# A change to a kernel

A Trainium2 kernel in Tile. Each change is traced through the code before it is run; then its result is given, and at the end why.

## The inputs

From the reference program:

~~~python
D_MODEL = 1024
BATCH = 1
SEQ = 512
DEPTH = 1
DEC_BATCH = 8
DEC_SEQ = 8
PAST_LEN = 4096
PAGE_SIZE = 128
HEAD_DIM = 64
D_RWKV = D_MODEL // 2
N_RWKV_HEADS = D_RWKV // HEAD_DIM
D_CONV = D_MODEL // 4
CONV_WIDTH = 31
D_XATTN = D_MODEL // 4
N_XATTN_HEADS = 4
XATTN_HEAD_DIM = D_XATTN // N_XATTN_HEADS
N_MEM = 256
LORA_DECAY = 64
LORA_A = 64
LORA_G = 160
D_SHIFT = 3 * D_RWKV + LORA_DECAY + LORA_A + LORA_G
N_BRANCH = 3
D_IN = D_SHIFT + 2 * D_CONV + D_XATTN + N_BRANCH * D_MODEL
D_FF = 2816
RMS_EPS = 1e-6
LN_EPS = 1e-5
GN_EPS = 64e-5
kernel_name = 'hybrid_rwkv7_conformer_conv_memxattn_macaron_step'
_first_inputs = setup_inputs
_narrow_inputs = setup_inputs
~~~

The reference program's inputs, by name, type and shape:

~~~text
x_prompt: float32 [1, 512, 1024]
mem_prompt: float32 [1, 256, 1024]
x_sample: float32 [8, 8, 1024]
state_wkv: float32 [1, 8, 8, 64, 64]
state_shift: float32 [1, 8, 1824]
state_conv: float32 [1, 8, 30, 256]
cache_mem_k: float32 [1, 8, 256, 4, 64]
cache_mem_v: float32 [1, 8, 256, 4, 64]
ffn1_norm: float32 [1, 1024]
ffn1_w_up: float32 [1, 1024, 5632]
ffn1_w_down: float32 [1, 2816, 1024]
mix_norm: float32 [1, 1024]
w_in: float32 [1, 1024, 5664]
mu_shift: float32 [1, 1824]
w0: float32 [1, 512]
w_decay_up: float32 [1, 64, 512]
a0: float32 [1, 512]
w_a_up: float32 [1, 64, 512]
w_g_up: float32 [1, 160, 512]
k_k: float32 [1, 512]
k_a: float32 [1, 512]
r_k: float32 [1, 8, 64]
gn_g: float32 [1, 512]
gn_b: float32 [1, 512]
w_rwkv_out: float32 [1, 512, 1024]
glu_b: float32 [1, 512]
conv_w: float32 [1, 31, 256]
conv_b: float32 [1, 256]
conv_ln_g: float32 [1, 256]
conv_ln_b: float32 [1, 256]
w_conv_out: float32 [1, 256, 1024]
w_mem_kv: float32 [1, 1024, 512]
w_xattn_out: float32 [1, 256, 1024]
w_o: float32 [1, 1024, 1024]
ffn2_norm: float32 [1, 1024]
ffn2_w_up: float32 [1, 1024, 5632]
ffn2_w_down: float32 [1, 2816, 1024]
final_norm: float32 [1024]
~~~

## The kernel

This version passes the check below. Parts that the changes do not touch are left out, as marked.

~~~python
from contextlib import ExitStack
import concourse.bass as bass
import concourse.tile as tile
from concourse import mybir
F32 = mybir.dt.float32
F32R = mybir.dt.float32r
AF = mybir.ActivationFunctionType
ALU = mybir.AluOpType
AX = mybir.AxisListType
PSUM = bass.MemoryType.PSUM
DRAM = bass.MemoryType.DRAM
D = 1024
SEQ = 512
NB = 8
TS = 8
N = SEQ + NB * TS
H = N // 2
FF = 2816
NF = FF // 128
FGROUPS = (6, 4, 4, 4, 4)
PLAIN = 5
NORMED = 1
ROOMS = (8, 9, 10, 11, 12, 0, 1, 2, 3, 4, 8, 9, 10, 11, 5, 6, 7, 0, 8, 9, 10, 11)
PLAN = ("A0 P0 I0 Y3 G0 P1 J0 I1 Y3 X1 J1 B0 X3 P2 I2 Y2 X2 P3 J2 X2 I3 C0 Z2 J3 B2 Z4 L0 Z2")
PADN = 8 * 65 + 8 * 9
GRP = 11
NPROB = 36
_COLS = {}
_NCOL = 0
# ... lines 30 to 34 left out
_CC = {"ident": 0, "ones": 128, "bd": 256, "cen": 384, "mp": 512, "ms": 640, "bm": 768, "eye": 776}
_NCC = 776 + GRP * 32
def _q8(t, q):
    return t.rearrange("p (b q) -> p b q", q=q)
class _Builder:
    def __init__(self, tc, a, dbg=None):
        self.tc, self.a, self.nc = tc, a, tc.nc
        self.V, self.A, self.T, self.G = tc.nc.vector, tc.nc.scalar, tc.nc.tensor, tc.nc.gpsimd
        self.dma = tc.nc.sync.dma_start
        self.store = tc.nc.sync.dma_start
        self.made, self.ya = {}, {}
        self.dbg = dbg or (lambda name, t: None)
    def par(self, name, i=0, rows=128):
        c = _COLS[name] + i
        return self.pv[:rows, c:c + 1]
    def con(self, name, w=128):
        return self.cst[:, _CC[name]:_CC[name] + w]
    def weight_pools(self, E=None, raw=0, split=0):
        self.wps, self.wqs, self.nw, self.nq = [self.wp] * 2, [self.wq] * 3, 0, 0
        if E:
            self.wps += [E(self.tc.tile_pool(name="we", bufs=raw, side="right"))] * raw
            self.wqs += [E(self.tc.tile_pool(name="wf", bufs=split, side="right"))] * split
    def wtile(self):
        self.nw += 1
        return self.wps[self.nw % len(self.wps)].tile([128, 1024], F32, name="w")
    def wparts(self):
        self.nq += 1
        return [self.wqs[self.nq % len(self.wqs)].tile([128, 512], F32R, name="w" + t) for t in "hl"]
    def wload(self, src, n, cap=512):
        w = self.wtile()[:, :n]
        self.dma(w if len(src.shape) == 2 else w.rearrange("p (j c) -> p j c", j=src.shape[1]), src)
        parts = []
        for c in range(0, n, cap):
            x = w[:, c:min(c + cap, n)]
            hl = [t[:, :x.shape[1]] for t in self.wparts()]
            self.split(hl[0], hl[1], x)
            parts.append(hl)
        return lambda i, a, b: parts[a // cap][i][:, a % cap:(b - 1) % cap + 1]
    def split(self, hi, lo, x):
        self.A.copy(hi, x)
        self.V.tensor_tensor(lo, x, hi.bitcast(F32), ALU.subtract)
    def bank(self, tag="p"):
        return self.ps[tag].tile([128, 512], F32, name=tag, tag=tag)
    def mm3(self, p, w, x, n, h, m=128):
        c = slice(h * H, (h + 1) * H)
        for k in range(n):
            self.mm3k(p, w(0, k * m, (k + 1) * m), w(1, k * m, (k + 1) * m), x[k], c, k, n)
    def mm3k(self, p, wh, wl, x, c, k, n):
        for i, (l, r) in enumerate(((wh, 0), (wh, 1), (wl, 0))):
            self.T.matmul(p, l, x[r][:, c], start=k == 0 and i == 0, stop=k == n - 1 and i == 2)
    def proj(self, src, x, n=8, m=128):
        w = self.wload(src, n * m, 512 // m * m)
        ps = []
        for h in range(2):
            p = self.bank()[:m, :H]
            self.mm3(p, w, x, n, h, m)
            ps.append((slice(h * H, (h + 1) * H), p))
        return ps
    def full(self, tag, *ops):
        for h in range(2):
            c = slice(h * H, (h + 1) * H)
            p = self.bank(tag)[:, :H]
            for i, (l, r) in enumerate(ops):
                self.T.matmul(p, l, r[:, c], start=i == 0, stop=i == len(ops) - 1)
            yield c, p
    def sums(self, tag, ops, sel, c):
        w = sel.shape[1]
        b = self.blocks(c)
        p = self.bank(tag)[:, :len(b) * w]
        for i, (o, _) in enumerate(b):
            for q, t in enumerate(ops):
                self.T.matmul(p[:, i * w:(i + 1) * w], t[:, o:o + 128], sel, start=q == 0, stop=q == len(ops) - 1)
        return p
    def spread(self, tag, r, c=slice(0, N)):
        b = self.blocks(c)
        for i0 in range(0, len(b), 4):
            d = slice(b[i0][0] + b[i0][1], b[i0:i0 + 4][-1][0] + 128)
            p = self.bank(tag)[:, :d.stop - d.start]
            for i, (o, f) in enumerate(b[i0:i0 + 4], i0):
                self.T.matmul(p[:, o + f - d.start:o + 128 - d.start], r[f:, i], self.con("ident")[f:, f:],
                              start=True, stop=True)
            yield d, p
    def heads(self, t, r):
        t = t.rearrange("p (b c) -> p b c", c=64)
        self.A.copy(t, r.unsqueeze(2).broadcast_to([128, 10, 64]))
        return t.rearrange("p (b h) c -> p b (h c)", h=2)
    @staticmethod
    def blocks(c):
        n = (c.stop - c.start) // 128
        b = [(c.start + 128 * i, 0) for i in range(n)]
        if (c.stop - c.start) % 128:
            b.append((c.stop - 128, c.start + 128 * (n + 1) - c.stop))
        return b
    def busy(self, l, r, n):
        p = self.bank()[:, :r.shape[1]]
        for _ in range(n):
            self.tc.keep_in_program_order(self.T.matmul(p, l, r, start=True, stop=True))
    def build(self):
        tc, a = self.tc, self.a
        with ExitStack() as st:
            E = st.enter_context
            cp = E(tc.tile_pool(name="cp", bufs=1))
            self.wp = E(tc.tile_pool(name="wp", bufs=2))
            self.wq = E(tc.tile_pool(name="wq", bufs=3))
            self.xp = E(tc.tile_pool(name="xp", bufs=1))
            dr = E(tc.tile_pool(name="dr", bufs=1, space=DRAM))
            self.dr2 = E(tc.tile_pool(name="dr2", bufs=2, space=DRAM))
            self.pv = cp.tile([128, _NCOL], F32, name="pv")
            self.cst = cp.tile([128, _NCC], F32, name="cst")
            self.eps = cp.tile([128, 2], F32, name="eps")
            self.omu = cp.tile([128, 15], F32, name="omu")
            self.oka = cp.tile([128, 4], F32, name="oka")
            self.d_x1 = [dr.tile([128, N], F32, name=f"d_x1{i}") for i in range(8)]
            self.d_mb = [dr.tile([128, N], F32, name=f"d_mb{i}") for i in range(8)]
            self.d_g0 = [dr.tile([128, N], F32, name=f"d_g0{i}") for i in range(8)]
            self.d_ya = [dr.tile([128, N], F32, name=f"d_ya{i}") for i in range(4)]
            self.d_w = [dr.tile([128, N], F32, name=f"d_w{i}") for i in range(4)]
            self.d_a = [dr.tile([128, N], F32, name=f"d_a{i}") for i in range(4)]
            self.d_gt = [dr.tile([128, N], F32, name=f"d_gt{i}") for i in range(4)]
            s_mem = ExitStack()
            mp = s_mem.enter_context(tc.tile_pool(name="mem", bufs=1))
            with ExitStack() as sf:
                F = sf.enter_context
                self.psum(F, p=8)
                x1p = F(tc.tile_pool(name="x1", bufs=1))
                fp = F(tc.tile_pool(name="f1", bufs=2))
                hp = F(tc.tile_pool(name="h1", bufs=1))
                self.strassen_pools(F)
                self.weight_pools(F, 2, 1)
                x = [x1p.tile([128, N], F32, name=f"x{k}") for k in range(8)]
                idle = fp.tile([128, H], F32, name="m1")[:, :128]
# ... lines 166 to 193 left out
            R = lambda name, bufs=1, st=sr: st.enter_context(tc.tile_pool(name=name, bufs=bufs, side="right"))
# ... lines 195 to 202 left out
            self.b1 = sb.enter_context(tc.tile_pool(name="b1", bufs=1))
            B = lambda name, bufs=1: sl.enter_context(tc.tile_pool(name=name, bufs=bufs))
# ... lines 205 to 209 left out
            for step in PLAN.split():
# ... lines 211 to 230 left out
                else:
                    self.conv(cv, us)
                    s_cv.close()
                    bp = sr.enter_context(tc.tile_pool(name="bp", bufs=1, side="right"))
# ... lines 235 to 241 left out
            x2p = E(tc.tile_pool(name="x2", bufs=1, side="right"))
            x = [x2p.tile([128, N], F32, name=f"x2{k}") for k in range(8)]
            fp = E(tc.tile_pool(name="f2", bufs=2, side="right"))
            with tc.tile_pool(name="mg", bufs=1) as mg, tc.tile_pool(name="mt", bufs=4) as mt:
                self.merge(x, mg, mt)
            sb.close()
            with tc.tile_pool(name="h2", bufs=1) as hp, ExitStack() as sf:
# ... lines 249 to 251 left out
    def padded(t):
        return _q8(t[:, :520], 65), _q8(t[:, 520:592], 9)
    def psum(self, E, **bufs):
        self.ps = {t: E(self.tc.tile_pool(name="ps" + t, bufs=n, space=PSUM)) for t, n in bufs.items()}
    def strassen_pools(self, F):
        self.xe = F(self.tc.tile_pool(name="xe", bufs=1))
        self.sp = F(self.tc.tile_pool(name="sp", bufs=4))
    def xg(self):
        return [[self.xp.tile([128, N], F32R, name=f"x{2 * k + i}") for i in range(2)] for k in range(8)]
    def rstd(self, fp, ss, c):
        q = self.sums("p", [ss], self.con("ones", 1), c)
        t = fp.tile([128, 5], F32, name="rt", bufs=2)[:, :q.shape[1]]
        self.V.tensor_scalar(t, q, 1.0 / D, 1e-6, ALU.mult, ALU.add)
        self.A.activation(t, t, AF.Sqrt)
        self.V.reciprocal(t, t)
        return t
    def rows(self, t, c, r=None):
        for d, p in self.spread("p", t.unsqueeze(2).broadcast_to([128, t.shape[1], 128]), c):
            if r is None:
                return p
            self.A.copy(r[:, d.start - c.start:d.stop - c.start], p)
        return r
    def sumsq(self, fp, ss, x, k, s):
        if k == 0:
            self.A.activation(ss[:, s], x[:, s], AF.Square)
        else:
            sq = fp.tile([128, N], F32, name="t1")
            self.A.activation(sq[:, s], x[:, s], AF.Square)
            self.V.tensor_tensor(ss[:, s], ss[:, s], sq[:, s], ALU.add)
    def operands(self, x, g, r, p):
        V = self.V
        t = self.sp.tile([128, 4, H], F32, name="n", bufs=NORMED)
# ... lines 284 to 286 left out
        two = lambda: self.sp.tile([128, N], F32, name="p").rearrange("p (i c) -> p i c", c=H)
        t13, t24 = two(), two()
        ops = {}
        def part(names, src):
            o = self.xe.tile([128, len(names), 2, H], F32R, name=names[0] + str(p))
            self.split(o[:, :, 0], o[:, :, 1], src)
            ops.update((n, o[:, i]) for i, n in enumerate(names))
# ... lines 294 to 301 left out
    def raws(self, wu, f):
        w = [self.wtile() for _ in range(2)]
        for m in range(2):
            self.dma(w[m], wu[2 * f + m])
        return w
    def strassen(self, fp, w, xs):
        V, A = self.V, self.A
        a11, a12, a21, a22 = (t.rearrange("p (k e c) -> p k e c", e=2, c=128)[:, :, e, :] for t in w for e in range(2))
        def total(u, v):
            s = self.sp.tile([128, N], F32, name="p")[:, :512].rearrange("p (k c) -> p k c", c=128)
            V.tensor_tensor(s, u, v, ALU.add)
            return s
        def product(p, src, b, first):
            hl = self.wparts()
            v = [t.rearrange("p (k c) -> p k c", c=128) for t in hl]
            self.split(v[0], v[1], src)
            for k in range(4):
                c = slice(128 * k, 128 * k + 128)
                for q, (l, o) in enumerate(((0, 0), (0, 1), (1, 0))):
                    self.T.matmul(p, hl[l][:, c], xs[k][b][:, o], start=first and k == 0 and q == 0,
                                  stop=k == 3 and q == 2, skip_group_check=True)
        pa, pb, pc = (self.bank()[:, :H] for _ in range(3))
        m1 = fp.tile([128, H], F32, name="m1")
        t1, t2 = (fp.tile([128, N], F32, name=n) for n in ("t1", "t2"))
# ... lines 326 to 343 left out
    def ffn(self, x, hp, fp, g, wu, wd, done, raw=None, mid=None, kv=()):
        V, A = self.V, self.A
        room = lambda s: [(self.xp if s < 8 else hp).tile([128, N], F32R, name=f"x{2 * s + i}") for i in range(2)]
        xg = self.xg()
        rn = fp.tile([128, N], F32, name="rn", bufs=1)
        c = slice(0, N)
        r = [rn[:, h * H:(h + 1) * H] for h in range(2)]
        for k in range(8):
# ... lines 352 to 355 left out
            if raw:
                if k == 0:
                    pre = [[(slice(h * H, (h + 1) * H), self.bank()[:, :H]) for h in range(2)] for _ in range(3)]
                hl = self.xe.tile([128, 2, 2, H], F32R, name=("t1", "b11")[k // 4] + str(k % 4))
# ... lines 360 to 379 left out
        def plain(f):
            t1, t2 = (fp.tile([128, N], F32, name=n) for n in ("t1", "t2"))
            for i, t in enumerate((t1, t2)):
                for (c, q), ri in zip(up(2 * f + i), r):
                    V.tensor_tensor(t[:, c], q, ri, ALU.mult)
                if i == 0:
                    A.activation(t1, t1, AF.Silu)
            return hidden(f, t1, t2)
        def down(m, h, f0):
            for c, p in self.proj(wd[m, :, f0 * 128:(f0 + len(h)) * 128], h, len(h)):
                V.scalar_tensor_tensor(x[m][:, c], p, 0.5, x[m][:, c], ALU.mult, ALU.add)
        def hidden(f, t1, t2):
            hj = room(ROOMS[f])
            V.tensor_tensor(t2, t2, t1, ALU.mult)
            self.split(hj[0], hj[1], t2)
            return hj
        first, xs = [], []
# ... lines 397 to 419 left out
        for m in range(8):
            o = self.xe.tile([128, 2, 2, H], F32R, name=("t1", "b11")[m // 4] + str(m % 4))
# ... lines 422 to 425 left out
        ss = self.sp.tile([128, N], F32, name="p")
# ... lines 427 to 453 left out
    def mem_load(self, mp):
        self.m = [self.xe.tile([128, 2, H], F32R, name=f"b22{k}")[:, :, :256] for k in range(4)]
        self.m += [self.xe.tile([128, 2, 2, H], F32R, name=f"t2{k}")[:, 0, :, :256] for k in range(4)]
        for j in range(2):
            w = self.wtile().rearrange("p (k t) -> p k t", k=4)
            self.dma(w, self.a["mem"][:, 4 * j:4 * j + 4, :])
            for k in range(4):
                t = self.m[4 * j + k]
                self.split(t[:, 0], t[:, 1], w[:, k])
        self.kv0 = mp.tile([128, 4, 256], F32, name="kv0")
    def mem_k(self):
        m = self.m
        for c in range(2):
            w = self.wload(self.a["wk"][c], 1024)
            p = self.bank()[:, :256]
            for k in range(8):
                self.mm3k(p, w(0, k * 128, (k + 1) * 128), w(1, k * 128, (k + 1) * 128), [m[k][:, 0], m[k][:, 1]],
                          slice(0, 256), k, 8)
            self.A.copy(self.kv0[:, c, :], p)
        self.dma(self.a["memk"], self.kv0[:, :2, :])
# ... lines 474 to 487 left out
    def mem_keep(self, kv):
        self.kT = kv.tile([128, 2, 2, 256], F32, name="kT")
        self.vm = kv.tile([128, 2, 256], F32, name="vm")
        self.G.memset(self.kT, 0.0)
        for h in range(2):
            o = slice(64 * h, 64 * h + 64)
            self.A.copy(self.kT[o, :, h, :], self.kv0[o, :2, :])
        self.A.copy(self.vm, self.kv0[:, 2:, :])
    def mix_norm(self, x, fp, s, r):
        if s.start == 0:
            self.xn = self.xg()
        for k in range(8):
            self.dma(self.d_x1[k][:, s], x[k][:, s])
            t = fp.tile([128, N], F32, name="t2")[:, :H]
            self.V.scalar_tensor_tensor(t, x[k][:, s], self.par("gm", k), r, ALU.mult, ALU.mult)
            self.split(self.xn[k][0][:, s], self.xn[k][1][:, s], t)
    def shifted(self, m, out, zp):
        V, A = self.V, self.A
        rows = 96 if m == 14 else 128
        p = self.proj(self.a["w14"] if m == 14 else self.a["win"][m], self.xn, 8, rows)
        self.z.reverse()
        z = self.z[0][:rows]
# ... lines 510 to 515 left out
        t = zp.tile([128, SEQ + 9 * NB], F32, name="zt")[:rows]
        A.activation(t, z[:, :SEQ + 9 * NB], AF.Copy, scale=self.par("mu", m, rows))
        om = self.omu[:rows, m:m + 1]
        V.scalar_tensor_tensor(out[:, :SEQ], z[:, 1:1 + SEQ], om, t[:, :SEQ], ALU.mult, ALU.add)
        V.scalar_tensor_tensor(_q8(out[:, SEQ:], 8), zs[:, :, 1:9], om, _q8(t[:, SEQ:], 9)[:, :, 1:9], ALU.mult, ALU.add)
    def lora(self, lp):
        a = self.a
        self.ssh = lp.tile([128, 15, NB], F32, name="ssh")
        self.sho = lp.tile([128, 15, 9], F32, name="sho")
        self.G.memset(self.sho[:, 14, :], 0.0)
        self.dma(self.ssh, a["ssh"])
        aux = lp.tile([128, 600], F32, name="aux")
        self.t11 = aux[64:96, :N].rearrange("p (h c t) -> p h c t", h=2, c=9)
        self.zz = aux[96:128, :16 * 33].rearrange("p (h c t) -> p h c t", h=2, c=8)
        self.z = [lp.tile([128, SEQ + 81], F32, name=f"z{i}") for i in range(2)]
        self.gi = lp.tile([128, PADN], F32, name="gi")
        self.st = [lp.tile([128, 128], F32, name=f"st{i}") for i in range(6)]
        self.ms = lp.tile([128, NB, 128], F32, name="ms")
        self.ax = lp.tile([128, 9, 64], F32, name="ax")
# ... lines 535 to 539 left out
        for t in self.st + [self.ms, self.ax]:
            self.G.memset(t, 0.0)
        with self.tc.tile_pool(name="lz", bufs=1) as zp:
            self.low_rank(zp)
    def low_rank(self, zp):
        V, A, T, a, b1 = self.V, self.A, self.T, self.a, self.b1
        two = lambda name, n: zp.tile([128, 2, n], F32R, name=name)
        sub = lambda o, x, hi: V.tensor_tensor(o, x, hi.bitcast(F32), ALU.subtract)
        wh, wl, gh, gl = two("wh", 512), zp.tile([128, 512], F32R, name="wl"), two("gh", 512), zp.tile(
            [128, 512], F32R, name="gl")
        xs, lg, gs = two("xs", N), two("lg", N), zp.tile([128, N], F32R, name="gs")
        x = b1.tile([128, N], F32, name="k")
        self.shifted(12, x, b1)
        A.activation(x[:64], x[:64], AF.Tanh)
        for i in range(2):
            o, q = slice(64 * i, 64 * i + 64), slice(64 - 64 * i, 128 - 64 * i)
            A.copy(xs[o, i], x[o])
            sub(xs[q, i], x[o], xs[o, i])
        x = b1.tile([128, N], F32, name="r")
        self.shifted(13, x, b1)
        A.activation(x, x, AF.Sigmoid)
        self.split(lg[:, 0], lg[:, 1], x)
        x = b1.tile([128, N], F32, name="av")[:96]
        self.shifted(14, x, b1)
        A.activation(x, x, AF.Sigmoid)
        A.copy(gs[:96], x)
        sub(gs[32:64], x[32:64], gs[32:64])
        t = b1.tile([128, 1024], F32, name="lt")
        self.dma(t, a["wda"])
        t = t.rearrange("p (i c) -> p i c", i=2)
        A.copy(wh, t)
        for i in range(2):
            o = slice(64 * i, 64 * i + 64)
            sub(wl[o], t[o, i], wh[o, i])
        t = [b1.tile([128, PADN], F32, name=n)[:, :512] for n in ("w", "g")]
        for i in range(2):
            self.dma(t[i], a["wg"][:, 512 * i:512 * i + 512])
            A.copy(gh[:, i], t[i])
        sub(gl, t[0], gh[:, 0])
        sub(gh[64:96, 1], t[1][64:96], gh[64:96, 1])
        def products(*ops):
            for h in range(2):
                c = slice(h * H, (h + 1) * H)
                p = self.bank("g")[:, :H]
                for q, (l, r) in enumerate(ops):
                    T.matmul(p, l, r[:, c], start=q == 0, stop=q == len(ops) - 1)
                yield c, p
        for j in range(4):
            ch = slice(128 * j, 128 * j + 128)
            for i, (par, out, name) in enumerate((("w0", self.d_w, "bv"), ("a0", self.d_a, ("k", "r")[j % 2]))):
                t = b1.tile([128, N], F32, name=name, bufs=2 - i)
                o = slice(64 * i, 64 * i + 64)
                for c, p in products((wh[:, i, ch], xs[:, i]), (wl[o, ch], xs[o, i])):
                    A.activation(t[:, c], p, AF.Sigmoid, bias=self.par(par, j))
                self.store(out[j], t)
            t = b1.tile([128, N], F32, name=("av", "zt")[j % 2])
            for c, p in products((gh[:, 0, ch], lg[:, 0]), (gh[:, 0, ch], lg[:, 1]), (gl[:, ch], lg[:, 0]),
                                 (gh[:96, 1, ch], gs[:96])):
                A.copy(t[:, c], p)
            self.store(self.d_gt[j], t)
    def glu(self, ap, cc):
        V, A, a = self.V, self.A, self.a
        us = []
        self.cs = [cc.tile([128, N], F32, name=f"cc{j}") for j in range(2)]
        for j in range(2):
            up = ap.tile([128, 30 + SEQ], F32, name=f"up{j}")
            ue = ap.tile([128, NB, 38], F32, name=f"ue{j}")
# ... lines 607 to 609 left out
            sg = ap.tile([128, N], F32, name="sg", bufs=2)
# ... lines 611 to 622 left out
    def conv(self, ap, us):
        V, A, a = self.V, self.A, self.a
# ... lines 625 to 635 left out
        mean = ap.tile([128, N], F32, name="sg", bufs=2)
# ... lines 637 to 639 left out
        for j in range(2):
            V.tensor_tensor(cs[j], cs[j], mean, ALU.subtract)
            sq.append(ap.tile([128, N], F32, name="sg", bufs=2))
            A.activation(sq[j], cs[j], AF.Square)
        p = self.sums("g", sq, self.con("ones", 1), slice(0, N))
        r = ap.tile([128, 5], F32, name="rt")
        A.activation(r, p, AF.Sqrt, scale=1.0 / 256, bias=self.eps[:, 1:2])
# ... lines 647 to 653 left out
    def conv_out(self, bp):
        self.cb = [[bp.tile([128, N], F32R, name=f"cb{j}{i}") for i in "hl"] for j in range(2)]
        for (hi, lo), c in zip(self.cb, self.cs):
            self.split(hi, lo, c)
    def softmax(self, ap, p, s):
        V, A = self.V, self.A
        n = p.shape[1]
        mx = ap.tile([128, 2], F32, name="mx", bufs=2)[:, :n]
        sm = ap.tile([128, 2], F32, name="sm", bufs=2)[:, :n]
        V.tensor_reduce(mx, p, op=ALU.max, axis=AX.X)
        V.tensor_scalar(mx, mx, -0.125, None, ALU.mult)
        for i in range(n):
            A.activation(s[:, i, :], p[:, i, :], AF.Exp, bias=mx[:, i:i + 1], scale=0.125, accum_out=sm[:, i:i + 1])
        V.reciprocal(sm, sm)
        return sm
    def attention(self, ap, op):
        V, A, T, a = self.V, self.A, self.T, self.a
        ident = self.con("ident")
        q = []
        for j in range(2):
            q.append(ap.tile([128, N], F32, name=f"q{j}"))
            for c, p in self.proj(a["win"][18 + j], self.xn):
                A.copy(q[j][:, c], p)
        self.oc = [[op.tile([128, N], F32R, name=f"oc{j}{i}") for i in "hl"] for j in range(2)]
        for j in range(2):
            for t in range(4):
                ps = self.bank("c").rearrange("p (h m) -> p h m", h=2)
                T.matmul(ps, q[j][:, t * 128:(t + 1) * 128], self.kT[:, j], start=True, stop=True)
                s = ap.tile([128, 2, 256], F32, name="s", bufs=2)
# ... lines 683 to 688 left out
                pt = ap.tile([128, 2, 2, 128], F32, name="pt", bufs=2)
                A.copy(pt, ps.rearrange("p (h m t) -> p h m t", h=2, m=2))
                ps = self.bank("c")[:, :256]
                ot = ap.tile([128, 128], F32, name="ot", bufs=2)
# ... lines 693 to 703 left out
        qs = ap.tile([128, 2, NB, 32], F32, name="qs")
# ... lines 705 to 711 left out
        for g in range(2):
            ps = self.bank("c")[:, :256]
            for b in range(4):
                kc = ap.tile([128, 2, 256], F32, name="kc", bufs=3)
# ... lines 716 to 718 left out
            s = ap.tile([128, 2, 256], F32, name="s", bufs=2)
# ... lines 720 to 724 left out
            pts = ap.tile([128, 256], F32, name="pts")
            A.copy(pts, ps[:, :256])
            for b in range(4):
                vc = ap.tile([128, 2, 256], F32, name="vc", bufs=3)
# ... lines 729 to 742 left out
    def gate(self, pool, n, i):
        g = pool.tile([128, N], F32, name="gate", bufs=2)
        for c, p in self.proj(self.a["win"][20 + 8 * n + i], self.xn):
            self.A.activation(g[:, c], p, AF.Sigmoid)
        return g
    def gated(self, pool, n, wname, y, i, first):
        g = self.gate(pool, n, i)
        for c, p in self.proj(self.a["w" + wname][i], y, 2):
            self.V.tensor_tensor(g[:, c], p, g[:, c], ALU.mult)
        if not first:
            m = pool.tile([128, N], F32, name="gm", bufs=1)
            self.dma(m, self.d_mb[i])
            self.V.tensor_tensor(g, g, m, ALU.add)
        self.store(self.d_mb[i], g)
    def prep(self, j):
        V, A, T, a = self.V, self.A, self.T, self.a
        b1, b2 = self.b1, self.b2[j % 2]
        con, par = self.con, self.par
        ident, bd = con("ident"), con("bd")
        tmp = lambda name, bufs=1: b1.tile([128, N], F32, name=name, bufs=bufs)
        def parts(t, o=0):
            return _q8(t[:, :SEQ], 64), _q8(t[:, SEQ:N], 8)
        k, r, v = tmp("k"), tmp("r"), tmp("v")
        sg = b1.tile([128, 640], F32, name="u1", bufs=2)[:, :N]
        self.dma(sg, self.d_w[j])
        w = b1.tile([128, PADN], F32, name="w")
        g = b1.tile([128, PADN], F32, name="g")
# ... lines 770 to 775 left out
        gc = b2.tile([128, 16], F32, name="gc")
# ... lines 777 to 780 left out
        ra = b2.tile([128, 9, 2, 64], F32, name="ra")
        kb = b1.tile([128, 9, 2, 64], F32, name="kb")
# ... lines 783 to 786 left out
        before = self.padded(g)[0][:, :, 0:64], self.padded(g)[1][:, :, 0:8]
        after = self.padded(g)[0][:, :, 1:65], self.padded(g)[1][:, :, 1:9]
        rafter = self.padded(rg)[0][:, :, 1:65], self.padded(rg)[1][:, :, 1:9]
        self.shifted(4 + j, k, b1)
        sq = b1.tile([128, 640], F32, name="u1", bufs=2)[:, :N]
        A.activation(sq, k, AF.Square, scale=par("kk", j))
        p = self.sums("g", [sq], bd[:, ::64], slice(0, N))
        rt = b1.tile([128, 10], F32, name="rt")
        A.activation(rt, p, AF.Sqrt)
        V.tensor_scalar(rt, rt, 1e-12, None, ALU.max)
        V.reciprocal(rt, rt)
        nr = b1.tile([128, 640], F32, name="u1", bufs=2)[:, :N]
        for c, p in self.spread("g", self.heads(b1.tile([128, 640], F32, name="u1", bufs=2), rt)):
            V.scalar_tensor_tensor(nr[:, c], k[:, c], par("kk", j), p, ALU.mult, ALU.mult)
        for o, x, y in zip(ra_a, parts(nr), before):
            V.scalar_tensor_tensor(o, x, -1.0, y, ALU.mult, ALU.mult)
        V.tensor_tensor(nr, nr, av, ALU.mult)
        for o, x, y in zip(kb_b, parts(nr), rafter):
            V.tensor_tensor(o, x, y, ALU.mult)
        A.activation(av, av, AF.Identity, scale=par("ka", j), bias=self.oka[:, j:j + 1])
        V.tensor_tensor(k, k, av, ALU.mult)
        for o, x, y in zip(kb_k, parts(k), rafter):
            V.tensor_tensor(o, x, y, ALU.mult)
        self.shifted(j, r, b1)
        for o, x, y in zip(ra_r, parts(r), after):
            V.tensor_tensor(o, x, y, ALU.mult)
        V.scalar_tensor_tensor(k, r, par("rk", j), k, ALU.mult, ALU.mult)
        self.shifted(8 + j, v, b1)
        bv = tmp("bv", 2)
        for c, p in self.full("g", (bd, k)):
            V.tensor_tensor(bv[:, c], p, v[:, c], ALU.mult)
        self.dbg(f"v{j}", v)
        self.dbg(f"bv{j}", bv)
        gr = b2.tile([128, 2, 9, 128], F32, name="gr")
        for c in range(0, 9, 4):
            n = min(4, 9 - c)
            m = con("mp" if c < 8 else "ms").unsqueeze(1).broadcast_to([128, n, 128])
            for h in range(2):
                o = slice(64 * h, 64 * h + 64)
                ps = self.bank("g")
                for i in range(n):
                    T.matmul(ps[:, i * 128:(i + 1) * 128], kb[o, c + i].rearrange("p a t -> p (a t)"),
                             ra[o, c + i].rearrange("p a t -> p (a t)"), start=True, stop=True)
                V.tensor_tensor(gr[:, h, c:c + n, :], ps[:, :n * 128].rearrange("p (i t) -> p i t", t=128), m, ALU.mult)
        kbt = b2.tile([128, 9, 128], F32, name="kbt")
        vu = b2.tile([128, 9, 128], F32, name="vu")
        for c in range(0, 9, 4):
            n = min(4, 9 - c)
            ps = self.bank("g")
            for i in range(n):
                T.transpose(ps[:, i * 128:(i + 1) * 128], kb[:, c + i].rearrange("p a t -> p (a t)"), ident)
            A.copy(kbt[:, c:c + n, :], ps[:, :n * 128].rearrange("p (i t) -> p i t", t=128))
            ps = self.bank("g")
            for i in range(n):
                T.transpose(ps[:64, i * 128:(i + 1) * 128], v[:, (c + i) * 64:(c + i + 1) * 64], ident)
            A.copy(vu[:64, c:c + n, :], ps[:64, :n * 128].rearrange("p (i t) -> p i t", t=128))
        self.made[j] = gr, kbt, vu, ra, gc, bv
    def chains(self, j):
        both = [self.chunks(i) for i in (j, j + 1)]
        samples = [s for i in (j, j + 1) for s in self.sample_chunk(i)]
        for step in range(24):
            for c in both:
                next(c)
            if step % 3 == 2 and samples:
                samples.pop(0)()
        for c in both:
            next(c, None)
        for i in (j, j + 1):
            self.mixed(i)
    def mixed(self, j):
        V, A, T = self.V, self.A, self.T
        con, par, b3 = self.con, self.par, self.b3
        gr, kbt, vu, ra, gc, bv = self.made[j]
        tag = "cg"[j % 2]
        sq, rs = (b3.tile([128, 640], F32, name="u2", bufs=3)[:, :N] for _ in range(2))
        for c0, c1 in ((0, 5), (5, 9)):
            c = slice(64 * c0, 64 * c1)
            p = self.bank(tag)[:, :64 * (c1 - c0)]
            T.matmul(_q8(p, 64), con("cen"), ra[:, c0:c1, 0, :], start=True, stop=True)
            A.copy(rs[:, c], p)
            A.activation(sq[:, c], rs[:, c], AF.Square)
        p = self.sums(tag, [sq], con("bd")[:, ::64], slice(0, N))
        rt = b3.tile([128, 10], F32, name="rt")
        A.activation(rt, p, AF.Sqrt, scale=1.0 / 64, bias=self.eps[:, 0:1])
        V.reciprocal(rt, rt)
        for c, p in self.spread(tag, self.heads(b3.tile([128, 640], F32, name="u2", bufs=3), rt)):
            V.tensor_tensor(rs[:, c], rs[:, c], p, ALU.mult)
        A.activation(rs, rs, AF.Identity, scale=par("gng", j), bias=par("gnb", j))
        V.tensor_tensor(rs, rs, bv, ALU.add)
        gt = b3.tile([128, N], F32, name="gt")
        self.dma(gt, self.d_gt[j])
        V.tensor_tensor(rs, gt, rs, ALU.mult)
        self.dbg(f"ya{j}", rs)
        if j < 2:
            self.store(self.d_ya[j], rs)
        else:
            self.ya[j] = self.room_ya(j)
            self.split(*self.ya[j], rs)
    def room_ya(self, j):
        return [self.b1.tile([128, 640], F32R, name=n, bufs=2)[:, :N] if n == "u1" else self.b1.tile([128, N], F32R, name=n)
                for n in (("k", "r"), ("av", "zt"), ("w", "g"), ("u1", "u1"))[j]]
    def load_ya(self):
        for j in range(2):
            t = self.wtile()[:, :N]
            self.dma(t, self.d_ya[j])
            self.ya[j] = self.room_ya(j)
            self.split(*self.ya[j], t)
    def inverse(self, j):
        V, A = self.V, self.A
        b1, gr = self.b1, self.made[j][0]
        s1 = self.dr2.tile([NPROB, 1024], F32, name="s1")
        s2 = self.dr2.tile([NPROB, 33 * 32], F32, name="s2")
        s3 = self.dr2.tile([18, 32, 33], F32, name="s3")
        np_ = 3 * NPROB
        lt = b1.tile([128, 1024], F32, name="lt")[:np_]
        tt = b1.tile([128, GRP, 32], F32, name="tt")[:np_]
        t2 = b1.tile([128, 368], F32, name="pr")[:np_, :32 * GRP].rearrange("p (t j) -> p t j", j=GRP)
# ... lines 904 to 910 left out
        sub = b1.tile([128, 11], F32, name="sub")[:np_]
# ... lines 912 to 915 left out
        for t in [*range(1, 22, 2), *range(23, 32)]:
            m = 2 if t < 22 else 1
            n, e = (t + m - 1) // 3 + 1, t + m
            pr = b1.tile([128, 368], F32, name="pr")[:np_, :n * m * e].rearrange("p (n m e) -> p n m e", n=n, m=m)
            V.tensor_tensor(pr, tt[:, :n, :e].unsqueeze(2).broadcast_to([np_, n, m, e]),
                            l3[:, t:e, :e].unsqueeze(1).broadcast_to([np_, n, m, e]), ALU.mult)
            V.tensor_reduce(tt[:, :n, t:e], pr, op=ALU.add, axis=AX.X)
            if m == 2:
                V.scalar_tensor_tensor(tt[:, :n, t + 1], tt[:, :n, t], sub[:, t // 2:t // 2 + 1], tt[:, :n, t + 1],
                                       ALU.mult, ALU.add)
        A.copy(t2, tt.rearrange("p j t -> p t j"))
        for g in range(3):
# ... lines 928 to 933 left out
    def joined(self, j):
        A, T, gr = self.A, self.T, self.made[j][0]
        t1, zz = self.t11, self.zz
        ps = self.bank("c").rearrange("p (h c t) -> p h c t", h=2, t=32)
        for h in range(2):
            for c in range(8):
                T.matmul(ps[96:128, h, c, :], gr[64:96, h, c, 96:128], t1[:, h, c, :], start=True, stop=True)
        for g in range(3):
            n = min(GRP, 32 - GRP * g)
            A.copy(zz.rearrange("p h c (j g) -> p h c g j", g=3)[:, :, :, g, :n],
                   ps[96:128, :, :, GRP * g:GRP * g + n])
        ps = self.bank("c").rearrange("p (h c t) -> p h c t", h=2, t=32)
        for h in range(2):
            for c in range(8):
                T.matmul(ps[64:96, h, c, :], zz[:, h, c, :32], gr[96:128, h, c, 96:128], start=True, stop=True)
        A.copy(gr[64:96, :, :8, 96:128], ps[64:96])
    def sides(self, j, c, ps, inter):
        T = self.T
        gr, kbt, vu, ra, gc, bv = self.made[j]
        for h in range(2):
            T.matmul(ps[64:, 64 * h:64 * h + 64], gr[:64, h, c, 64:], vu[:64, c, 64 * h:64 * h + 64],
                     start=h == 0 or not inter, stop=not inter)
        for i, (l, r) in enumerate(inter):
            T.matmul(ps[64:, :128], l, r, start=False, stop=i == len(inter) - 1)
        xs = self.b3.tile([128, 128], F32, name="xs", bufs=2)
        self.A.copy(xs[64:], ps[64:, :128])
        return xs
    def solve(self, j, c, ps, xs):
        gr, kbt, vu, ra, gc, bv = self.made[j]
        for h in range(2):
            self.T.matmul(ps[64:, 128 + 64 * h:192 + 64 * h], gr[64:, h, c, 64:], xs[64:, 64 * h:64 * h + 64],
                          start=True, stop=True)
        self.A.copy(vu[64:, c, :], ps[64:, 128:256])
    def outputs(self, j, c, ps, states):
        gr, kbt, vu, ra, gc, bv = self.made[j]
        for h in range(2):
            s = slice(64 * h, 64 * h + 64)
            self.T.matmul(ps[s, 384:448], vu[:, c, s], gr[:, h, c, :64], start=True, stop=not states)
        for i, (t, m) in enumerate(states):
            self.T.matmul(ps[:, 384 + t.start:384 + t.stop], m, ra[:, c, 0, t], start=False, stop=i == len(states) - 1)
        self.A.copy(ra[:, c, 0, :], ps[:, 384:448])
    def chunks(self, j):
        V, A, T = self.V, self.A, self.T
        gr, kbt, vu, ra, gc, bv = self.made[j]
        st = self.st[3 * (j % 2):3 * (j % 2) + 3]
        m = None
        for c in range(8):
            ps = self.bank("cg"[j % 2])
            xs = self.sides(j, c, ps, [(ra[:, c, 1, :], m)] if c else [])
            yield
            self.solve(j, c, ps, xs)
            yield
            T.matmul(ps[:, 256:384], kbt[:, c, :], vu[:, c, :], start=True, stop=True)
            mn = st[c % 3]
            if c:
                mg = self.b3.tile([128, 128], F32, name=f"mg{j % 2}")
                A.activation(mg, m, AF.Copy, scale=gc[:, c:c + 1])
            for h in range(2):
                s = slice(64 * h, 64 * h + 64)
                if c:
                    V.scalar_tensor_tensor(mn[s, s], ps[s, 256 + 64 * h:320 + 64 * h], gc[s, c:c + 1], mg[s, s],
                                           ALU.mult, ALU.add)
                else:
                    V.tensor_scalar(mn[s, s], ps[s, 256 + 64 * h:320 + 64 * h], gc[s, c:c + 1], None, ALU.mult)
            self.outputs(j, c, ps, [(slice(0, 64), m)] if c else [])
            m = mn
            yield
        for h in range(2):
            s = slice(64 * h, 64 * h + 64)
            self.store(self.a["wso"][j, s], m[s, s])
    def sample_chunk(self, j):
        V, A, T = self.V, self.A, self.T
        gr, kbt, vu, ra, gc, bv = self.made[j]
        b3, ms, ax = self.b3, self.ms, self.ax
        halves = [slice(0, 64), slice(64, 128)]
        def first():
            for s in halves:
                self.dma(ms[s, :, s], self.a["wst"][j, s])
            A.copy(_q8(ax.rearrange("p b t -> p (b t)"), 72)[:, :, :8], _q8(ra[:, 8, 1, :], 8))
            first.ps = self.bank("c")
            first.xs = self.sides(j, 8, first.ps, [(ax[:, b, :], ms[:, b, :]) for b in range(NB)])
        def second():
            self.solve(j, 8, first.ps, first.xs)
            self.outputs(j, 8, first.ps, [(slice(8 * b, 8 * b + 8), ms[:, b, :]) for b in range(NB)])
        def third():
            ps = self.bank("c").rearrange("p (b v) -> p b v", v=64)
            for s in halves:
                vx = b3.tile([128, 640], F32, name="u2", bufs=3)[:, :NB * 64].rearrange("p (b v) -> p b v", v=64)
                V.tensor_tensor(vx, vu[:, 8:9, s].broadcast_to([128, NB, 64]),
                                self.con("bm", NB).unsqueeze(2).broadcast_to([128, NB, 64]), ALU.mult)
                T.matmul(ps[s], kbt[:, 8, s], vx, start=True, stop=True)
            for s in halves:
                V.tensor_tensor(ms[s, :, s], ms[s, :, s], ps[s], ALU.add)
                V.tensor_tensor(ms[s, :, s], ms[s, :, s], gc[s, 8:16].unsqueeze(2).broadcast_to([64, NB, 64]), ALU.mult)
                self.store(self.a["wss"][j, s], ms[s, :, s])
        return first, second, third
    def merge(self, x, mg, mt):
        V, A, a = self.V, self.A, self.a
        ya = [self.ya[j] for j in range(4)]
        mh = []
        for i in range(8):
            g = mt.tile([128, N], F32, name="gate")
            self.dma(g, self.d_g0[i])
            mb = mt.tile([128, N], F32, name="mb")
            self.dma(mb, self.d_mb[i])
            mh.append([mg.tile([128, N], F32R, name=f"m{q}{i}") for q in "hl"])
            if i % 2 == 0:
                w = self.wload(a["wya"][i:i + 2].rearrange("j p c -> p j c"), 1024)
            for h in range(2):
                c = slice(h * H, (h + 1) * H)
                p = self.bank()[:, :H]
                o = i % 2 * 512
                self.mm3(p, lambda q, f, t: w(q, o + f, o + t), ya, 4, h)
                V.tensor_tensor(g[:, c], p, g[:, c], ALU.mult)
                V.tensor_tensor(g[:, c], mb[:, c], g[:, c], ALU.add)
                if i == 7:
                    self.split(mh[i][0][:, c], mh[i][1][:, c], g[:, c])
            if i < 7:
                self.split(mh[i][0], mh[i][1], g)
        for m in range(8):
            x1 = mt.tile([128, N], F32, name="x1")
# ... lines 1055 to 1058 left out
    def final(self, x, fp, s, r, ks=range(8)):
        for k in ks:
            self.V.scalar_tensor_tensor(x[k][:, s], x[k][:, s], self.par("gf", k), r, ALU.mult, ALU.mult)
            (self.nc.scalar.dma_start if s.start and k % 2 else self.dma)(self.a["y"][:, k, s], x[k][:, s])
def _prep(inp):
# ... lines 1064 to 1069 left out
    def chan(t):
        n, c = t.shape
        return np.ascontiguousarray(t.T.reshape(c // 128, 128, n).transpose(1, 0, 2))
    def wt(w, cols=128):
        K, M = w.shape
        return np.ascontiguousarray(
            w.reshape(K // 128, 128, M // cols, cols).transpose(2, 1, 0, 3).reshape(M // cols, 128, K // 128 * cols))
    def vec(v):
        n = v.shape[0]
        if n % 128:
            v = np.concatenate([v, np.zeros(128 - n % 128, v.dtype)])
        return v.reshape(-1, 128).T
# ... lines 1082 to 1116 left out
    same = (i[:, None] // 64 == i[None, :] // 64).astype(np.float32)
# ... lines 1118 to 1133 left out
_OUTS = {
# ... lines 1135 to 1137 left out
def _unpack(o):
    import numpy as np
    y = o["y"].transpose(2, 1, 0).reshape(N, D)
    sh = o["sho"].transpose(2, 1, 0).reshape(9, 15 * 128)[:, :1824]
    cv = o["cvo"].transpose(2, 3, 1, 0).reshape(9, 30, 256)
    ws = o["wso"].reshape(1, 1, 8, 64, 64).transpose(0, 1, 2, 4, 3)
    wss = o["wss"].reshape(8, 64, NB, 64).transpose(2, 0, 3, 1)[None]
    mk = o["memk"].transpose(2, 1, 0).reshape(1, 1, 256, 4, 64)
    mv = o["memv"].transpose(1, 0, 2).reshape(1, 1, 256, 4, 64)
    out = (y[None, :SEQ], y[SEQ:].reshape(NB, TS, D), ws, sh[None, 0:1], cv[None, 0:1], mk, mv, wss, sh[None, 1:],
           cv[None, 1:])
    return tuple(np.ascontiguousarray(t) for t in out)
def kernel(**inputs):
# ... lines 1151 to 1156 left out
    for n, v in arrays.items():
        a[n] = nc.dram_tensor(n, v.shape, mybir.dt.from_np(v.dtype), kind="ExternalInput").ap()
    for n, s in _OUTS.items():
        a[n] = nc.dram_tensor(n, s, F32, kind="ExternalOutput").ap()
# ... lines 1161 to 1165 left out
~~~

## The check

Each version is built for the chip and then run in the instruction-level simulator with its race detector on. The run must end, and the outputs must be finite and agree with the reference within bounds. A version can fail by a data race, a semaphore race, a deadlock, NaN or inf, wrong values, a read of memory that it has not written, or a refusal by the build. The simulator fills memory that was never written with NaN and refuses most reads of bytes that still belong to an earlier tile. Tile gives a tile its slot at its first write; tiles of one tag take their slots in the order in which the code first writes them, while other ready work may be reordered; a deadlock over slots is found when the kernel is built. The race detector takes semaphore waits and drains, with what follows from them, as order. Queue order serves between TensorE's matmuls and transposes, except in the row-tile case below; on another engine it does not order a compute instruction's write after an earlier compute instruction's read, whatever the distance. It also counts as data races, when nothing orders them, two engines on one PSUM bank and 32-partition quadrant, reads included; two matmuls from different row tiles of one tiling mode into one bank and quadrant; and two Pool instructions in which different Q7 cores both read or both write the same 16 partitions, the cores being counted from each operand's start partition. A wait on an engine's compute instruction covers its earlier compute instructions. Most reads of SBUF or PSUM bytes last written under another tensor's name are refused, padding included.

## Change 1, to the kernel above

~~~diff
--- before.py
+++ after.py
@@ -529,7 +529,7 @@
         self.zz = aux[96:128, :16 * 33].rearrange("p (h c t) -> p h c t", h=2, c=8)
         self.z = [lp.tile([128, SEQ + 81], F32, name=f"z{i}") for i in range(2)]
         self.gi = lp.tile([128, PADN], F32, name="gi")
-        self.st = [lp.tile([128, 128], F32, name=f"st{i}") for i in range(6)]
+        self.st = [lp.tile([128, 2, 128], F32, name=f"st{i}") for i in range(3)]
         self.ms = lp.tile([128, NB, 128], F32, name="ms")
         self.ax = lp.tile([128, 9, 64], F32, name="ax")
         for t in self.z:
@@ -829,7 +829,9 @@
                              ra[o, c + i].rearrange("p a t -> p (a t)"), start=True, stop=True)
                 V.tensor_tensor(gr[:, h, c:c + n, :], ps[:, :n * 128].rearrange("p (i t) -> p i t", t=128), m, ALU.mult)
         kbt = b2.tile([128, 9, 128], F32, name="kbt")
-        vu = b2.tile([128, 9, 128], F32, name="vu")
+        if j % 2 == 0:
+            self.vu = self.b3.tile([128, 9, 2, 128], F32, name="vu")
+        vu = self.vu[:, :, j % 2, :]
         for c in range(0, 9, 4):
             n = min(4, 9 - c)
             ps = self.bank("g")
@@ -842,15 +844,8 @@
             A.copy(vu[:64, c:c + n, :], ps[:64, :n * 128].rearrange("p (i t) -> p i t", t=128))
         self.made[j] = gr, kbt, vu, ra, gc, bv
     def chains(self, j):
-        both = [self.chunks(i) for i in (j, j + 1)]
         samples = [s for i in (j, j + 1) for s in self.sample_chunk(i)]
-        for step in range(24):
-            for c in both:
-                next(c)
-            if step % 3 == 2 and samples:
-                samples.pop(0)()
-        for c in both:
-            next(c, None)
+        self.chunks(j, lambda: samples and samples.pop(0)())
         for i in (j, j + 1):
             self.mixed(i)
     def mixed(self, j):
@@ -955,7 +950,7 @@
                      start=h == 0 or not inter, stop=not inter)
         for i, (l, r) in enumerate(inter):
             T.matmul(ps[64:, :128], l, r, start=False, stop=i == len(inter) - 1)
-        xs = self.b3.tile([128, 128], F32, name="xs", bufs=2)
+        xs = self.b3.tile([128, 128], F32, name="xt")
         self.A.copy(xs[64:], ps[64:, :128])
         return xs
     def solve(self, j, c, ps, xs):
@@ -972,35 +967,58 @@
         for i, (t, m) in enumerate(states):
             self.T.matmul(ps[:, 384 + t.start:384 + t.stop], m, ra[:, c, 0, t], start=False, stop=i == len(states) - 1)
         self.A.copy(ra[:, c, 0, :], ps[:, 384:448])
-    def chunks(self, j):
+    def chunks(self, j, beside):
         V, A, T = self.V, self.A, self.T
-        gr, kbt, vu, ra, gc, bv = self.made[j]
-        st = self.st[3 * (j % 2):3 * (j % 2) + 3]
+        made = [self.made[j + i] for i in range(2)]
+        vb = self.vu
+        parts = [(i, h, slice(64 * h, 64 * h + 64)) for i in range(2) for h in range(2)]
+        col = lambda o, i, h: slice(o + 128 * i + 64 * h, o + 128 * i + 64 * h + 64)
         m = None
         for c in range(8):
-            ps = self.bank("cg"[j % 2])
-            xs = self.sides(j, c, ps, [(ra[:, c, 1, :], m)] if c else [])
-            yield
-            self.solve(j, c, ps, xs)
-            yield
-            T.matmul(ps[:, 256:384], kbt[:, c, :], vu[:, c, :], start=True, stop=True)
-            mn = st[c % 3]
-            if c:
-                mg = self.b3.tile([128, 128], F32, name=f"mg{j % 2}")
-                A.activation(mg, m, AF.Copy, scale=gc[:, c:c + 1])
+            ps = self.bank("c")
+            for i, h, s in parts:
+                gr, kbt, vu, ra, gc, bv = made[i]
+                T.matmul(ps[64:, col(0, i, h)], gr[:64, h, c, 64:], vu[:64, c, s], start=i == h == 0, stop=not c,
+                         skip_group_check=True)
+            for i in range(2) if c else []:
+                T.matmul(ps[64:, 128 * i:128 * i + 128], made[i][3][:, c, 1, :], m[:, i, :], start=False, stop=True,
+                         skip_group_check=True)
+            xs = self.b3.tile([128, 256], F32, name="xs")
+            A.copy(xs[64:], ps[64:, :256])
+            for i, h, s in parts:
+                T.matmul(ps[64:, col(0, i, h)], made[i][0][64:, h, c, 64:], xs[64:, col(0, i, h)], start=True, stop=True)
+            A.copy(vb[64:, c].rearrange("p i v -> p (i v)"), ps[64:, :256])
+            for i, h, s in parts:
+                gr, kbt, vu, ra, gc, bv = made[i]
+                T.matmul(ps[s, 256 + 64 * i:320 + 64 * i], kbt[:, c, s], vu[:, c, s], start=True, stop=True)
+            mn = self.st[c % 3]
+            for i in range(2):
+                g = made[i][4][:, c:c + 1]
+                if c:
+                    mg = self.b3.tile([128, 128], F32, name="mg", bufs=2)
+                    A.activation(mg, m[:, i], AF.Copy, scale=g)
+                for h in range(2):
+                    s = slice(64 * h, 64 * h + 64)
+                    p = ps[s, 256 + 64 * i:320 + 64 * i]
+                    if c:
+                        V.scalar_tensor_tensor(mn[s, i, s], p, g[s], mg[s, s], ALU.mult, ALU.add)
+                    else:
+                        V.tensor_scalar(mn[s, i, s], p, g[s], None, ALU.mult)
+            for i in range(2):
+                gr, kbt, vu, ra, gc, bv = made[i]
+                o = slice(384 + 64 * i, 448 + 64 * i)
+                for h in range(2):
+                    s = slice(64 * h, 64 * h + 64)
+                    T.matmul(ps[s, o], vu[:, c, s], gr[:, h, c, :64], start=True, stop=not c)
+                if c:
+                    T.matmul(ps[:, o], m[:, i], ra[:, c, 0, :], start=False, stop=True)
+                A.copy(ra[:, c, 0, :], ps[:, o])
+            m = mn
+            beside()
+        for i in range(2):
             for h in range(2):
                 s = slice(64 * h, 64 * h + 64)
-                if c:
-                    V.scalar_tensor_tensor(mn[s, s], ps[s, 256 + 64 * h:320 + 64 * h], gc[s, c:c + 1], mg[s, s],
-                                           ALU.mult, ALU.add)
-                else:
-                    V.tensor_scalar(mn[s, s], ps[s, 256 + 64 * h:320 + 64 * h], gc[s, c:c + 1], None, ALU.mult)
-            self.outputs(j, c, ps, [(slice(0, 64), m)] if c else [])
-            m = mn
-            yield
-        for h in range(2):
-            s = slice(64 * h, 64 * h + 64)
-            self.store(self.a["wso"][j, s], m[s, s])
+                self.store(self.a["wso"][j + i, s], m[s, i, s])
     def sample_chunk(self, j):
         V, A, T = self.V, self.A, self.T
         gr, kbt, vu, ra, gc, bv = self.made[j]
~~~

### Trace

1. The diff, hunk by hunk.
- lora: `self.st` goes from six [128,128] tiles to three [128,2,128] tiles, pool lp.
- prep: `vu` leaves b2 and becomes half `j % 2` of `self.vu`, [128,9,2,128], tag "vu" in b3, created on even j.
- chains: the generators go; `chunks(j, beside)` is called once and pops one sample step per chunk.
- sides: the `xs` tile becomes tag "xt" without `bufs=2`.
- chunks: both j of a pair share one bank `self.bank("c")` per chunk; new tiles "xs" [128,256] and "mg" (bufs=2); the `wso` stores are re-indexed.

2. `self.st`. Bytes are unchanged: 3 × 1024 = 6 × 512. The loop `for t in self.st + [self.ms, self.ax]: self.G.memset(t, 0.0)` zeroes all three. Chunks write only `mn[s, i, s]`, so the off-diagonal blocks read through `m[:, i]` remain zero. Chunk c writes st[c % 3] and reads st[(c−1) % 3]; c=7 writes st[1], reads st[0]. The stores read `m[s, i, s]`, written at c=7.

3. Slot of "vu". The bufs of b3 and the PLAN dispatch are left out. From the printed method names, PLAN reads P0 … P1 … B0 … P2 … P3 … B2, taking P as prep and B as chains. P0 first-writes tile one, P1 fills half 1, B0 holds the last readers, and P2 creates tile two after B0. Even with one slot, the release needs only work written earlier. `vb = self.vu` at B0 is tile one and at B2 tile two, matching `made[j]`. The b3 space total cannot be formed; 9216 bytes arrive there while b2 loses "vu".

4. Who writes `vu` before reads? `A.copy(vu[:64, c:c + n, :], ...)` fills rows 0–63 for c=0..8. Rows 64–127 of chunk c come from `A.copy(vb[64:, c].rearrange("p i v -> p (i v)"), ps[64:, :256])`, a contiguous 256 columns with i·128 + h·64 matching `col(0, i, h)`. Chunk 8 is filled by `solve` in the sample step. The full-height reads `vu[:, c, s]` follow those copies.

5. "xt". The samples pop as first0, second0, third0, first1, second1, third1 after c=0..5; at c=6,7 the list is empty. second0 reads xt before first1 writes the next one, so a single slot suffices. "xs" of chunk c is read by the four solve matmuls before chunk c+1 writes. "mg" holds i=0 and i=1 in two slots.

6. Tag "c" slots. first0 holds a bank from after c=0 to second0 after c=1, while chunk 1 takes another: two live banks. The count for "c" is left out, but the old order (first after step 2, chunk 1 of even j on "c" at steps 3–5, second after step 5) also held two, so the need has not risen.

7. Columns of the bank: sides 0–255, state 256–383, outputs 384–447 (i=0) and 448–511 (i=1). All fit 512.

8. Sides accumulation. The Trainium skill, "PSUM — Partial Sum Buffer", states that a first matmul clears the written-bits of the whole bank on the quadrants it writes, and that a non-first matmul overwrites where bits are clear and adds where set. `start=i == h == 0` clears quadrants 2,3 once; the three others overwrite columns 64–255. The inter matmuls into `ps[64:, 128 * i:128 * i + 128]` then add where bits are set. Shapes: `ra[:, c, 1, :]` is K=128, M=64; `m[:, i, :]` is K=128, N=128. The sum is right.

9. Row tiles in sides and solve. Sides use operands on partitions 0–63 (row tile 0, 64×64). Solve uses partitions 64–127, into the same quadrants. Are they ordered? Solve reads `xs`, written by `A.copy(xs[64:], ps[64:, :256])`, which waits on all sides. That wait closes it. The next chunk's sides take a new tile, whose slot waits on release.

10. State matmuls. Each is single, `start=True, stop=True`; `kbt[:, c, s]` (M=64) against `vu[:, c, s]` gives the diagonal block s,s of the old product, read at `ps[s, 256 + 64 * i:...]`. Later starts clear bits, not data. Vector and Scalar accesses to this one tile are serialised by Tile per bank.

11. Outputs, c>0. For i=0: h=0 starts on partitions 0–63, h=1 starts on 64–127, distinct quadrants, so neither clears the other. `T.matmul(ps[:, o], m[:, i], ra[:, c, 0, :], start=False, stop=True)` adds on all four. i=1 starts only after that group in TensorE order, and the same skill page states matmuls complete in program order. Values are right. At c=0, `stop=not c` is True and each is single.

12. Group bookkeeping. The flag `skip_group_check=True` shows that groups are checked; the Trainium skill does not say how. It is set on sides and inter, where several groups share one start. In the old code, at c>0, h=0 started with `stop=False`, h=1 had neither flag, and one inter matmul over `ps[64:, :128]` closed them. Now, at c>0, the four sides have stop False and two inter matmuls each carry `stop=True`, all skipped by the check. The solve matmuls that follow, `start=True` without the skip flag, open on the same region. Does the check see a group left open? The start was issued under the skip flag and stops were issued, so under either reading (flags ignored or recorded) nothing is pending. At c=0 all four carry stop True. The output groups have their own start on each half and one stop covering both halves, each closed before i=1 starts.

13. Vector operands. `scalar_tensor_tensor(mn[s, i, s], p, g[s], mg[s, s], ...)` has one PSUM tensor input; `g[s]` and `mg[s, s]` start on the same partition, 0 or 64, as `p` does. `mg` is written whole by the activation from `m[:, i]`. `gc` column c belongs to `made[i]`, the right j.

14. Strided operands. `vu[:, 8:9, s].broadcast_to(...)` in `third` now steps through a wider row, still inside the partition. `vu[:64, c, s]` remains a contiguous 64 columns. All offsets are whole fp32 elements.

15. Removed block. The generators carried no manual waits; Tile derives order from tile accesses. `mixed(i)` reads `ra[:, c0:c1, 0, :]` after all eight chunks and six sample steps. `ms` is stored in third0 before first1 reloads it.

16. Weighing. No fault follows from the printed lines. The riskiest new access is the shared-bank accumulation of four side products plus two inter products, closed by `start=i == h == 0` with disjoint columns. The remaining uncertainty is SBUF space after "vu" moves into b3, whose lifetime and neighbours are not printed, and the group check. The forecast is a pass.

Verdict before the run: it passes the check (chance of passing: 70 in 100).

### Result

The version passed the check.

## Why change 1 passed

A near version failed with a data race:

~~~text
PsumBankConflict: PSUM bank conflict (core 0): PE WRITE(c_7909) and the earlier PE WRITE(c_7909) both use PSUM bank 7, partitions 64-95, and nothing orders them: the earlier instruction is PE instruction #4934 and engine PE is only synchronized with PE instructions through #4929. PSUM collision: two Tensor Engine matmuls from different row tiles (stationary operands at SBUF partitions 0 and 64, tiling mode 64x64) write the same PSUM bank quadrant (partitions 64-127 and 64-127) without ordering. The PE array runs different row tiles of one tiling mode concurrently; on trn2 this is NRT error 1004 (PSUM_COLLISION) at 4 or more fp32 columns per matmul and silently wrong sums at 1-2 columns.
[cut]
~~~

From that version to this one (the hunks that bear on the fault; one other is left out):

~~~diff
--- before.py
+++ after.py
@@ -530,5 +530,5 @@
         self.z = [lp.tile([128, SEQ + 81], F32, name=f"z{i}") for i in range(2)]
         self.gi = lp.tile([128, PADN], F32, name="gi")
-        self.st = [lp.tile([128, 2, 64], F32, name=f"st{i}") for i in range(3)]
+        self.st = [lp.tile([128, 2, 128], F32, name=f"st{i}") for i in range(3)]
         self.ms = lp.tile([128, NB, 128], F32, name="ms")
         self.ax = lp.tile([128, 9, 64], F32, name="ax")
@@ -538,5 +538,5 @@
         for t in self.padded(self.gi):
             self.G.memset(t[:, :, 0:1], 1.0)
-        for t in [self.ms, self.ax]:
+        for t in self.st + [self.ms, self.ax]:
             self.G.memset(t, 0.0)
         with self.tc.tile_pool(name="lz", bufs=1) as zp:
@@ -981,6 +981,6 @@
                 T.matmul(ps[64:, col(0, i, h)], gr[:64, h, c, 64:], vu[:64, c, s], start=i == h == 0, stop=not c,
                          skip_group_check=True)
-            for i, h, s in parts if c else []:
-                T.matmul(ps[64:, col(0, i, h)], made[i][3][s, c, 1, :], m[s, i, :], start=False, stop=True,
+            for i in range(2) if c else []:
+                T.matmul(ps[64:, 128 * i:128 * i + 128], made[i][3][:, c, 1, :], m[:, i, :], start=False, stop=True,
                          skip_group_check=True)
             xs = self.b3.tile([128, 256], F32, name="xs")
~~~

The fragile place is the accumulation of the side products and the inter products into `ps[64:, :256]` of one "c" bank. Nothing but TensorE queue order separates those matmuls. The rule comes from the message and agrees with the Trainium skill, "PSUM — Partial Sum Buffer": different row tiles of one tiling mode may not write one bank and quadrant without synchronisation.

In the near version the inter product was `T.matmul(ps[64:, col(0, i, h)], made[i][3][s, c, 1, :], m[s, i, :], ...)`. This is 64x64. With h=0 its stationary operand starts at partition 0, and with h=1 at partition 64. Both write partitions 64-127, directly behind side matmuls whose stationary operand is `gr[:64, h, c, 64:]`. The message shows that pattern: `c_7909`, operands at 0 and 64, mode 64x64, partitions 64-127. The likely later instruction is an h=1 inter matmul; the message names no source line.

This version contracts over all 128 partitions: `made[i][3][:, c, 1, :], m[:, i, :]`. No row tile at 64 appears before the `xs` copy, which orders solve behind the sides. The sum equals the per-head products because `self.st` is [128, 2, 128], is zeroed by `for t in self.st + [self.ms, self.ax]`, and is written only at `mn[s, i, s]`. The earlier kernel's `sides` was protected by the same full-height operands. A chip run: not run.

The trace in hindsight. Steps 2, 8 and 9 carried the forecast: zero off-diagonal blocks, "K=128, M=64" for the inter operand, and the `xs` copy between sides and solve. Step 9 tested row tiles for sides against solve only; it never put the question for the inter matmuls, where the near version broke, so that risk was closed by the shape in step 8 without being named. Steps 3 and 6 rested on left-out lines (PLAN dispatch, bufs of b3, slot count of "c"), and step 12 on a guess about the group check. The pass settles those doubts and SBUF space for the build and the simulator.

To carry over. When a change puts several 64-row matmuls into one PSUM bank, list each stationary operand's start partition and K beside the quadrants it writes, accumulating ones included. Two of one tiling mode that start at 0 and 64 and share a quadrant need a wait or an explicit drain between them.
